# A change to a kernel

A Trainium2 kernel in Tile. Each change is traced through the code before it is run; then its result is given, and at the end why.

## The inputs

From the reference program:

~~~python
D_MODEL = 2048
BATCH = 1
SEQ = 256
DEPTH = 2
N_MEM = 256
EPS = 1e-6
SC_WIDTH = 1024
SC_KERNEL = 3
SSD_HEADS = 32
SSD_HEAD_DIM = 64
SSD_WIDTH = SSD_HEADS * SSD_HEAD_DIM
SSD_STATE = 128
SSD_GROUPS = 4
SSD_CONV = 4
SSD_CHUNK = 128
SSD_CONV_DIM = SSD_WIDTH + 2 * SSD_GROUPS * SSD_STATE
DT_MIN = 0.001
DT_MAX = 0.1
MLA_HEADS = 16
MLA_Q_RANK = 768
MLA_KV_RANK = 512
MLA_NOPE = 128
MLA_ROPE = 64
MLA_V = 128
MLA_WIDTH = MLA_HEADS * MLA_V
ROPE_THETA = 10000.0
Q_BLOCK = 128
MEM_HEADS = 4
MEM_HEAD_DIM = 128
MEM_WIDTH = MEM_HEADS * MEM_HEAD_DIM
EVEN_SPLITS = (SC_WIDTH, SC_WIDTH, SC_WIDTH, SC_WIDTH,
               SSD_WIDTH, SSD_CONV_DIM, SSD_HEADS, MEM_WIDTH, MEM_WIDTH)
EVEN_IN = sum(EVEN_SPLITS)
EVEN_OUT = SC_WIDTH + SSD_WIDTH + MEM_WIDTH
ODD_SPLITS = (MLA_Q_RANK, MLA_KV_RANK, MLA_ROPE, MLA_WIDTH, MEM_WIDTH, MEM_WIDTH)
ODD_IN = sum(ODD_SPLITS)
ODD_OUT = MLA_WIDTH + MEM_WIDTH
kernel_name = "hybrid_shortconv_ssd_mla_memory"
~~~

The reference program's inputs, by name, type and shape:

~~~text
x: float32 [1, 256, 2048]
mem: float32 [1, 256, 2048]
positions: int32 [1, 256]
mem_norm_w: float32 [2048]
norm0_w: float32 [2048]
w_in0: float32 [2048, 10272]
sc_conv_w: float32 [3, 1024]
ssd_conv_w: float32 [4, 3072]
ssd_conv_b: float32 [3072]
ssd_dt_bias: float32 [32]
ssd_a_log: float32 [32]
ssd_d: float32 [32]
ssd_norm_w: float32 [2048]
mem_k0: float32 [2048, 512]
mem_v0: float32 [2048, 512]
w_out0: float32 [3584, 2048]
norm1_w: float32 [2048]
w_in1: float32 [2048, 4416]
mla_q_norm_w: float32 [768]
mla_kv_norm_w: float32 [512]
mla_w_uq: float32 [768, 3072]
mla_w_ukv: float32 [512, 4096]
mem_k1: float32 [2048, 512]
mem_v1: float32 [2048, 512]
w_out1: float32 [2560, 2048]
final_norm_w: float32 [2048]
~~~

## The kernel

This version passes the check below. Parts that the changes do not touch are left out, as marked.

~~~python
from contextlib import ExitStack
import numpy as np
import concourse.bass as bass
import concourse.tile as tile
from concourse import mybir
from concourse.masks import make_identity
from concourse._compat import with_exitstack
F32 = mybir.dt.float32
F32R = mybir.dt.float32r
BF16 = mybir.dt.bfloat16
I32 = mybir.dt.int32
AF = mybir.ActivationFunctionType
ALU = mybir.AluOpType
AX = mybir.AxisListType
P = 128
T = 256
D = 2048
EPS = 1e-6
NEG = -1.0e30
MAGIC = 12582912.0
SPLIT_AHEAD = 2
LOAD_AHEAD = 2
SUB = 1024
RAW = 2048
N_SLOTS = 51
_COLS = {}
_NCOL = 0
# ... lines 28 to 31 left out
_SSD_B = 16
_SSD_C = 20
# ... lines 34 to 39 left out
    for _ in range(5):
# ... lines 41 to 45 left out
class _Stream:
    def __init__(self, nc, pool, raw_bufs, w_bufs):
        self.nc, self.pool, self.raw_bufs, self.w_bufs = nc, pool, raw_bufs, w_bufs
        self.units, self.subs, self.raws = [], [], []
        self.n_load = self.n_split = 0
    def add(self, src, step, kts, mm, post, name, sub=SUB):
        n = src.shape[1]
        assert n == step * kts
        ui = len(self.units)
        first = len(self.subs)
        off = 0
        while off < n:
            ln = min(RAW, n - off)
            ri = len(self.raws)
            self.raws.append(dict(src=src[:, off:off + ln], n=ln, name=f"{name}r{off}"))
            so = 0
            while so < ln:
                sl = min(sub, ln - so)
                self.subs.append(dict(raw=ri, off=so, n=sl, k0=(off + so) // step, step=step, name=f"{name}_{off + so}"))
                so += sl
            off += ln
        self.units.append(dict(first=first, last=len(self.subs), kts=kts, mm=mm, post=post, name=name))
    def _load(self, upto):
        while self.n_load < min(upto, len(self.raws)):
            r = self.raws[self.n_load]
            t = self.pool.tile([P, RAW], F32, name=f"raw_{r['name']}", tag="raw", bufs=self.raw_bufs)
# ... lines 72 to 80 left out
    def _split(self, upto):
        while self.n_split < min(upto, len(self.subs)):
# ... lines 83 to 86 left out
            h = self.pool.tile([P, SUB], F32R, name=f"wh_{s['name']}", tag="wh", bufs=self.w_bufs)
            l = self.pool.tile([P, SUB], F32R, name=f"wl_{s['name']}", tag="wl", bufs=self.w_bufs)
# ... lines 89 to 92 left out
    def prefetch(self):
        self._load(LOAD_AHEAD)
    def run(self):
        live = []
        for u in self.units:
            acc = None
            for si in range(u["first"], u["last"]):
                s = self.subs[si]
                self._split(si + 1 + min(SPLIT_AHEAD, 2 * si))
                self._load(s["raw"] + 1 + LOAD_AHEAD)
                st = s["step"]
                for kk in range(s["n"] // st):
                    k = s["k0"] + kk
                    acc = u["mm"](acc, k, k == 0, k == u["kts"] - 1,
                                  s["h"][:, kk * st:(kk + 1) * st], s["l"][:, kk * st:(kk + 1) * st])
                live = [g for g in live if next(g, self) is not self]
            g = u["post"](acc)
            if g is not None and next(g, self) is not self:
                live.append(g)
        while live:
            live = [g for g in live if next(g, self) is not self]
@with_exitstack
def trunk_kernel(ctx, tc, a, out):
    nc = tc.nc
    V, A, G, PE = nc.vector, nc.scalar, nc.gpsimd, nc.tensor
    cst = ctx.enter_context(tc.tile_pool(name="cst", bufs=1))
    slot = ctx.enter_context(tc.tile_pool(name="slot", bufs=N_SLOTS))
    wp = ctx.enter_context(tc.tile_pool(name="wp", bufs=1))
    tp = ctx.enter_context(tc.tile_pool(name="tp", bufs=2))
    pmm = ctx.enter_context(tc.tile_pool(name="pmm", bufs=3, space=bass.MemoryType.PSUM))
    pat = ctx.enter_context(tc.tile_pool(name="pat", bufs=3, space=bass.MemoryType.PSUM))
    pyy = ctx.enter_context(tc.tile_pool(name="pyy", bufs=2, space=bass.MemoryType.PSUM))
    def S(name, dt=F32):
        return slot.tile([P, 512], dt, name=name, tag="s")
    def tmp(name, tag, bufs=2, shape=(P, T), dt=F32):
        return tp.tile(list(shape), dt, name=name, tag=tag, bufs=bufs)
    stream = _Stream(nc, wp, 3, 4)
    ups = []
    for i in range(3):
        u_ = cst.tile([P, T + 4], F32, name=f"up{i}")
        G.memset(u_[:, 0:3], 0.0)
        ups.append(u_)
    def next_up():
        ups.append(ups.pop(0))
        return ups[-1]
    warm = cst.tile([P, 1], F32, name="warm")
    V.memset(warm, 0.0)
    A.activation(warm, warm, AF.Tanh)
    cols = cst.tile([P, _NCOL], F32, name="cols")
    A.dma_start(cols, a["cols"])
    def col(name, i=0, n=P):
        return cols[:n, _COLS[name] + i:_COLS[name] + i + 1]
    c0 = _COLS["cv_w"]
    G.tensor_scalar(cols[:, c0:c0 + 120], cols[:, c0:c0 + 120], 0.5, None, ALU.mult)
    ident = cst.tile([P, P], F32, name="ident")
    make_identity(nc, ident)
    identb = cst.tile([P, P], BF16, name="identb")
    G.tensor_copy(identb, ident)
    ones = cst.tile([P, P], F32, name="ones")
    G.memset(ones, 1.0)
    dbc = cst.tile([P, 32], F32, name="dbc")
    A.dma_start(dbc, a["ssd_d"].partition_broadcast(P))
    mask_qk = cst.tile([P, P], BF16, name="mask_qk")
    G.memset(mask_qk, 0.0)
    G.affine_select(out=mask_qk, in_=mask_qk, compare_op=ALU.is_ge, fill=NEG, base=0, pattern=[[-1, P]],
                    channel_multiplier=1)
    mask_kq = cst.tile([P, 2, P], BF16, name="mask_kq")
    G.memset(mask_kq, 0.0)
    G.affine_select(out=mask_kq, in_=mask_kq, compare_op=ALU.is_ge, fill=NEG, base=0, pattern=[[0, 2], [1, P]],
                    channel_multiplier=-1)
    sel = cst.tile([64, 32], F32R, name="sel")
    G.tensor_copy(sel[0:32], ident[0:32, 0:32])
    G.tensor_copy(sel[32:64], ident[32:64, 32:64])
    perm = cst.tile([P, 4, 32], F32, name="perm")
    for i in range(4):
        G.tensor_copy(perm[:, i, :], ident[:, (i ^ 1) * 32:(i ^ 1) * 32 + 32])
    perm = perm.rearrange("p a b -> p (a b)")
    dram = ctx.enter_context(tc.tile_pool(name="dram", bufs=1, space=bass.MemoryType.DRAM))
    x1d = [dram.tile([P, 4 * T], F32, name=f"x1d{g}") for g in range(4)]
    def rsqrt(ssq, n, out):
        m = ssq.shape[1]
        v = tmp("nv", "nv", 2, (P, 4))[:, :m]
        V.tensor_scalar(v, ssq, 1.0 / n, EPS, ALU.mult, ALU.add)
        f = tmp("nf", "nf", 2, (P, 4))[:, :m]
        V.tensor_copy(f, v.bitcast(I32))
        V.tensor_scalar(f, f, -0.5, 1597463007.0, ALU.mult, ALU.add)
        yi = tmp("ni", "ni", 2, (P, 4), I32)[:, :m]
        V.tensor_copy(yi, f)
        y = yi.bitcast(F32)
        for i in range(4):
            V.tensor_tensor(f, y, y, ALU.mult)
            V.scalar_tensor_tensor(f, f, -0.5, v, ALU.mult, ALU.mult)
            nxt = out if i == 3 else tmp("ny", "ny", 3, (P, 4))[:, :m]
            V.scalar_tensor_tensor(nxt, f, 1.5, y, ALU.add, ALU.mult)
            y = nxt
    def rcol(accs, n, name):
        pc = pat.tile([P, 2], F32, name=f"{name}_pc", tag="at")
        for i in range(2):
            for k, acc in enumerate(accs):
                PE.matmul(pc[:, i:i + 1], acc[:, i * P:(i + 1) * P], ones[:, 0:1], start=k == 0, stop=k == len(accs) - 1)
        r = tmp(f"{name}_r", "rcol", 3, (P, 2))
        rsqrt(pc, n, r)
        return r
    def rbcast(r, name, tag="rb", bufs=2):
        pb = pat.tile([P, T], F32, name=f"{name}_pb", tag="at")
        for i in range(2):
            dg = tmp("dg", "dg", 2, (P, P))
            V.tensor_scalar(dg, ident, r[:, i:i + 1], None, ALU.mult)
            PE.matmul(pb[:, i * P:(i + 1) * P], ones, dg, start=True, stop=True)
        rb = tmp(name, tag, bufs)
        A.copy(rb, pb)
        return rb
    def hl(dst, src):
        A.copy(dst[:, 0:T], src)
        V.tensor_tensor(dst[:, T:2 * T], src, dst.bitcast(F32)[:, 0:T], ALU.subtract)
    def mm_st(x, m=P):
        def f(ps, k, first, last, wh, wl):
            if ps is None:
                ps = pmm.tile([P, 512], F32, name="ps_mm", tag="mm")
            PE.matmul(ps[:m], wh, x[k], start=first, stop=False)
            PE.matmul(ps[:m, 0:T], wl, x[k][:, 0:T], start=False, stop=last)
            return ps
        return f
    def mm_tm(x):
        def f(ps, k, first, last, wh, wl):
            if ps is None:
                ps = [pmm.tile([P, 512], F32, name=f"ps_tm{i}", tag="mm") for i in range(2)]
            for i in range(2):
                h, l = x[k][:, i * P:(i + 1) * P], x[k][:, T + i * P:T + (i + 1) * P]
                PE.matmul(ps[i], h, wh, start=first, stop=False)
                PE.matmul(ps[i], h, wl, start=False, stop=False)
                PE.matmul(ps[i], l, wh, start=False, stop=last)
            return ps
        return f
    def ev(ps, dst, m=P, scale=None):
        s1 = tmp("s1", "s1", 3)
        if scale is None:
            A.copy(s1[:m], ps[:m, T:2 * T])
            V.tensor_tensor(dst, ps[:m, 0:T], s1[:m], ALU.add)
        else:
            A.mul(s1[:m], ps[:m, T:2 * T], scale)
            V.scalar_tensor_tensor(dst, ps[:m, 0:T], scale, s1[:m], ALU.mult, ALU.add)
    def silu(zh, name, dst=None):
        th = tmp(f"{name}_th", "th", 2)
        A.activation(th, zh, AF.Tanh)
        zs = tmp(name, "zs", 2) if dst is None else dst
        V.scalar_tensor_tensor(zs, th, 1.0, zh, ALU.add, ALU.mult)
        return zs
    memx = []
    x0 = []
    def load_mem(at):
        if at % 1024 == 0:
            i = at // 1024
            memx.append(S(f"memx{i}"))
            nc.sync.dma_start(memx[i], a["memT"][:, 2 * i * T:(2 * i + 2) * T])
    stream.hook = load_mem
    def load_x():
        for i in range(8):
            x0.append(S(f"x0_{i}"))
            nc.sync.dma_start(x0[i], a["xT"][:, 2 * i * T:(2 * i + 2) * T])
    class _Lazy:
        def __init__(self, n, ahead, make):
            self.t, self.n, self.ahead, self.make = [], n, ahead, make
        def __getitem__(self, k):
            while len(self.t) < min(self.n, k + 1 + self.ahead):
                self.t.append(self.make(len(self.t)))
            return self.t[k]
    st = {}
    def make_mem(k):
        src = memx[k // 2][:, (k % 2) * T:(k % 2 + 1) * T]
        t = S(f"memHL{k}", F32R)
        A.activation(t[:, 0:T], src, AF.Copy, scale=col("mem_g", k))
        V.scalar_tensor_tensor(t[:, T:2 * T], src, col("mem_g", k), t.bitcast(F32)[:, 0:T], ALU.mult, ALU.subtract)
        if k % 2 == 1:
            sq = S("msq")
            G.tensor_tensor(sq, memx[k // 2], memx[k // 2], ALU.mult)
            if k == 1:
                st["macc"] = sq
            else:
                G.tensor_tensor(st["macc"], st["macc"], sq, ALU.add)
        return t
    memHL = _Lazy(16, 2, make_mem)
    hHL = []
    def x_norm():
        acc = S("xacc")
        for i in range(8):
            if i == 0:
                load_x()
                A.square(acc, x0[i])
            else:
                sq = S("sq2")
                A.square(sq, x0[i])
                G.tensor_tensor(acc, acc, sq, ALU.add)
        for _ in range(4):
            yield
        rc = rcol([acc[:, 0:T], acc[:, T:2 * T]], D, "r0")
        yield
        r0 = rbcast(rc, "r0b")
        for k in range(16):
            hn = tmp("hn", "hn", 2)
            V.scalar_tensor_tensor(hn, x0[k // 2][:, (k % 2) * T:(k % 2 + 1) * T], col("g0", k), r0, ALU.mult, ALU.mult)
            hh = S(f"h{k}", F32R)
            hl(hh, hn)
            hHL.append(hh)
    kT = {}
    vm = {}
    def rope_tables():
        rs_ = [S(f"rp{i}") for i in range(3)]
        R_ = lambda i: rs_[i // 2][:, (i % 2) * T:(i % 2 + 1) * T]
        pi_ = S("posi", I32)[:, 0:T]
        nc.sync.dma_start(pi_, a["pos"].partition_broadcast(P))
        ang = R_(0)
        V.tensor_copy(ang, pi_)
        yield
        G.tensor_scalar(ang, ang, col("inv"), None, ALU.mult)
        aH = S("angH", F32R)[:, 0:T]
        V.tensor_copy(aH, ang)
        aL = R_(1)
        aHf = aH.bitcast(F32)
        G.tensor_tensor(aL, ang, aHf, ALU.subtract)
        cs = _inv_2pi_pieces()
        f = R_(2)
        G.tensor_scalar(f, aHf, cs[4], None, ALU.mult)
        t1, t2 = R_(3), R_(4)
        for src, i, rnd in ((aL, 3, 0), (aHf, 3, 0), (aL, 2, 0), (aHf, 2, 1), (aL, 1, 1), (aHf, 1, 1), (aL, 0, 1), (aHf, 0, 1)):
            G.tensor_scalar(t1, src, cs[i], None, ALU.mult)
            if rnd:
                G.tensor_scalar(t2, t1, MAGIC, None, ALU.add)
                G.tensor_scalar(t2, t2, MAGIC, None, ALU.subtract)
                G.tensor_tensor(t1, t1, t2, ALU.subtract)
            G.tensor_tensor(f, f, t1, ALU.add)
            yield
            yield
        G.tensor_scalar(t2, f, MAGIC, None, ALU.add)
        G.tensor_scalar(t2, t2, MAGIC, None, ALU.subtract)
        G.tensor_tensor(f, f, t2, ALU.subtract)
        yield
        V.tensor_scalar(f, f, 0.4999999, -0.4999999, ALU.min, ALU.max)
        sn = cst.tile([P, T], F32, name="sinT")
        cs_ = cst.tile([P, T], F32, name="cosT")
        A.activation(sn, f, AF.Sin, scale=2 * np.pi)
        A.activation(t1, f, AF.Sin, scale=np.pi)
        G.tensor_scalar(sn, sn, col("sgn"), None, ALU.mult)
        G.tensor_tensor(t1, t1, t1, ALU.mult)
        G.tensor_scalar(cs_, t1, -2.0, 1.0, ALU.mult, ALU.add)
        st["sin"], st["cos"] = sn, cs_
    def mem_norm():
        acc = st["macc"]
        rc = rcol([acc[:, 0:T], acc[:, T:2 * T]], D, "rmc")
        st["rmc"] = rc
        yield
        st["rm"] = rbcast(rc, "rm", "rm", 1)
    def put_k(l, j, ps):
        if j % 2 == 0:
            kT[l, j // 2] = S(f"kT{l}_{j}")
        k = kT[l, j // 2][:, (j % 2) * T:(j % 2 + 1) * T]
        ev(ps, k)
        return k
    def post_k0(pss):
        ks = [put_k(0, j, ps) for j, ps in enumerate(pss)]
        yield from x_norm()
        yield
        yield from mem_norm()
        yield
        for k in ks:
            V.tensor_tensor(k, k, st["rm"], ALU.mult)
    def post_k1(j):
        def f(ps):
            k = put_k(1, j, ps)
            V.tensor_tensor(k, k, st["rm"], ALU.mult)
        return f
    def post_v(l):
        def f(ps):
            vm[l] = []
            for i in range(2):
                v = S(f"vm{l}_{i}")
                A.mul(v, ps[i], st["rmc"][:, i:i + 1])
                vm[l].append(v)
        return f
    def mm_k0(pss, k, first, last, wh, wl):
        if pss is None:
            pss = [(pmm if i < 2 else pyy).tile([P, 512], F32, name=f"ps_k0{i}", tag="mm" if i < 2 else "py") for i in range(4)]
        for i in range(4):
            PE.matmul(pss[i], wh[:, i * P:(i + 1) * P], memHL[k], start=first, stop=False)
            PE.matmul(pss[i][:, 0:T], wl[:, i * P:(i + 1) * P], memHL[k][:, 0:T], start=False, stop=last)
        return pss
    stream.add(a["wk0"][0], 512, 16, mm_k0, post_k0, "wk0", sub=512)
    stream.add(a["wv0"][0], 512, 16, mm_tm(memHL), post_v(0), "wv0")
    for j in range(4):
        stream.add(a["wk1"][j], P, 16, mm_st(memHL), post_k1(j), f"wk1_{j}")
    stream.add(a["wv1"][0], 512, 16, mm_tm(memHL), post_v(1), "wv1")
    yHL = {}
    def post_dt(ps):
        ds = [S(f"dts{i}") for i in range(3)]
        D_ = lambda i, n=T: ds[i // 2][0:32, (i % 2) * T:(i % 2) * T + n]
# ... lines 388 to 390 left out
        na = D_(1)
        V.scalar_tensor_tensor(na, v, -1.0, v, ALU.mult, ALU.min)
        u = D_(2)
        A.activation(u, na, AF.Exp)
# ... lines 395 to 404 left out
        V.scalar_tensor_tensor(q, q, 2.0, u, ALU.mult, ALU.mult)
        dt = D_(2)
        V.scalar_tensor_tensor(dt, v, 0.0, q, ALU.max, ALU.add)
        na_ = tmp("nega", "nega", 1, (32, 1))
        A.activation(na_, col("a_log", 0, 32), AF.Exp)
        dA = D_(0)
        V.tensor_scalar(dA, dt, na_, -1.0, ALU.mult, ALU.mult)
        ac = D_(3)
        for c in range(2):
            V.tensor_tensor_scan(ac[:, c * P:(c + 1) * P], ones[:32], dA[:, c * P:(c + 1) * P], 0.0, ALU.mult, ALU.add)
        e1 = D_(4, P)
        A.activation(e1, ac[:, P:T], AF.Exp)
        acHL = S("acHL", F32R)[0:64, 0:384]
        lo = S("aclo")[0:32, 0:384]
        A.copy(acHL[0:32, 0:T], ac)
        A.copy(acHL[0:32, T:384], e1)
        V.tensor_tensor(lo[:, 0:T], ac, acHL.bitcast(F32)[0:32, 0:T], ALU.subtract)
        V.tensor_tensor(lo[:, T:384], e1, acHL.bitcast(F32)[0:32, T:384], ALU.subtract)
        A.copy(acHL[32:64, :], lo)
        de = D_(1, P)
        A.activation(de, ac[:, 0:P], AF.Exp, bias=ac[:, P - 1:P], scale=-1.0)
        V.tensor_tensor(de, de, dt[:, 0:P], ALU.mult)
        yield
        yield
        yield
        yield
        yield
        yield
        pt = pat.tile([P, 160], F32, name="pt_dt", tag="at")
        for i, src in enumerate((ac[:, 0:P], ac[:, P:T], dt[:, 0:P], dt[:, P:T], de)):
            PE.transpose(pt[:, i * 32:(i + 1) * 32], src, ident[:32, :32])
        nac = cst.tile([P, 64], F32, name="nac")
        A.mul(nac, pt[:, 0:64], -1.0)
        dtt = cst.tile([P, 96], F32, name="dtt")
        A.copy(dtt, pt[:, 64:160])
        st["acHL"], st["nac"], st["dtt"] = acHL, nac, dtt
    def conv(up, j, taps, wname, dst, bias=None):
        if bias is None:
            V.tensor_scalar(dst, up[:, taps - 1:taps - 1 + T], col(wname, j * taps + taps - 1), None, ALU.mult)
        else:
            V.tensor_scalar(dst, up[:, taps - 1:taps - 1 + T], col(wname, j * taps + taps - 1), bias, ALU.mult, ALU.add)
        for t in range(taps - 2, -1, -1):
            V.scalar_tensor_tensor(dst, up[:, t:t + T], col(wname, j * taps + t), dst, ALU.mult, ALU.add)
    def conv_silu(ps, j, dst):
        up = next_up()
        ev(ps, up[:, 3:3 + T])
        c = tmp("cv", "ta", 2)
        conv(up, j, 4, "cv_w", c, col("cv_b", j))
        th = tmp("cth", "th", 2)
        A.activation(th, c, AF.Tanh)
        V.scalar_tensor_tensor(dst, th, 1.0, c, ALU.add, ALU.mult)
    Bt, Ct, cbT, Btok = {}, {}, {}, {}
    def post_B(g):
        def f(ps):
            if g % 2 == 0:
                Bt[g] = S(f"Bt{g}")
                Bt[g + 1] = Bt[g][:, T:2 * T]
                Bt[g] = Bt[g][:, 0:T]
            conv_silu(ps, _SSD_B + g, Bt[g])
            yield
            yield
            pt = pat.tile([P, P], F32, name="ptB", tag="at")
            PE.transpose(pt, Bt[g][:, 0:P], ident)
            if g == 0:
                Bk = S("Btok")
                for i in range(4):
                    Btok[i] = Bk[:, i * P:(i + 1) * P]
            A.copy(Btok[g], pt)
        return f
    def post_C(g):
        def f(ps):
            if g % 2 == 0:
                Ct[g] = S(f"Ct{g}")
                Ct[g + 1] = Ct[g][:, T:2 * T]
                Ct[g] = Ct[g][:, 0:T]
                cbT[g] = S(f"cbT{g}")
                cbT[g + 1] = cbT[g][:, T:2 * T]
                cbT[g] = cbT[g][:, 0:T]
            conv_silu(ps, _SSD_C + g, Ct[g])
            yield
            yield
            pc = pat.tile([P, T], F32, name="pcb", tag="at")
            for c in range(2):
                PE.matmul(pc[:, c * P:(c + 1) * P], Bt[g][:, c * P:(c + 1) * P], Ct[g][:, c * P:(c + 1) * P],
                          start=True, stop=True)
            A.copy(cbT[g], pc)
        return f
    def post_xs(j):
        def f(ps):
            g, jj = j // 4, j % 4
            if jj == 0:
                st["py"] = [pyy.tile([P, 512], F32, name=f"py{g}_{c}", tag="py") for c in range(2)]
                st["xsd"] = [S(f"xsd{g}_{c}") for c in range(2)]
            py, xsd = st["py"], st["xsd"]
            xs = tmp("xs", "xs", 2)
            conv_silu(ps, j, xs)
            ms, css = [], []
            dtt = st["dtt"]
            for hh in range(2):
                h = 2 * j + hh
                pb = pat.tile([P, 384], F32, name="pb", tag="at")
                PE.matmul(pb, sel[:, h:h + 1].to_broadcast([64, P]), st["acHL"], start=True, stop=False)
                PE.matmul(pb[:, 0:T], identb, mask_kq.rearrange("p a b -> p (a b)"), start=False, stop=True)
                m = tmp("m", "m", 4)
                for c in range(2):
                    A.activation(m[:, c * P:(c + 1) * P], pb[:, c * P:(c + 1) * P], AF.Exp,
                                 bias=st["nac"][:, c * 32 + h:c * 32 + h + 1])
                G.tensor_tensor(m, m, cbT[g], ALU.mult)
                cs = tmp("cs", "cs", 4, (P, P))
                V.tensor_tensor(cs, pb[:, T:384], Ct[g][:, P:T], ALU.mult)
                ms.append(m)
                css.append(cs)
            yield
            yield
            pt = pat.tile([P, 2, 2, 64], F32, name="ptx", tag="at")
            for c in range(2):
                PE.transpose(pt[:, c].rearrange("p h d -> p (h d)"), xs[:, c * P:(c + 1) * P], ident)
            xd = tmp("xd", "xd", 2, (P, 2, 2, 64))
            bc = lambda ap: ap.unsqueeze(2).to_broadcast([P, 2, 64])
            for c in range(2):
                V.tensor_tensor(xd[:, c], pt[:, c], bc(dtt[:, c * 32 + 2 * j:c * 32 + 2 * j + 2]), ALU.mult)
                V.tensor_tensor(xsd[c][:, jj * P:(jj + 1) * P].rearrange("p (h d) -> p h d", h=2), pt[:, c],
                                bc(dbc[:, 2 * j:2 * j + 2]), ALU.mult)
            xe = tmp("xe", "xe", 2, (P, 2, 64))
            V.tensor_tensor(xe, pt[:, 0], bc(dtt[:, 64 + 2 * j:64 + 2 * j + 2]), ALU.mult)
            yield
            pse = pat.tile([P, P], F32, name="pse", tag="at")
            PE.matmul(pse, Btok[g], xe.rearrange("p h d -> p (h d)"), start=True, stop=True)
            se = tmp("se", "se", 2, (P, P))
            A.copy(se, pse)
            for hh in range(2):
                o = slice(jj * P + hh * 64, jj * P + hh * 64 + 64)
                PE.matmul(py[0][:, o], ms[hh][:, 0:P], xd[:, 0, hh, :], start=True, stop=True)
                PE.matmul(py[1][:, o], ms[hh][:, P:T], xd[:, 1, hh, :], start=True, stop=False)
                PE.matmul(py[1][:, o], css[hh], se[:, hh * 64:(hh + 1) * 64], start=False, stop=True)
        return f
    def post_z(g):
        def f(ps):
            py, xsd = st["py"], st["xsd"]
            zs = []
            for c in range(2):
                th = S("zth")
                A.activation(th, ps[c], AF.Tanh, scale=0.5)
                V.scalar_tensor_tensor(th, th, 1.0, ps[c], ALU.add, ALU.mult)
                zs.append(th)
            yield
            yield
            ssq_ = tmp("gss", "gss", 2, (P, 2))
            for c in range(2):
                V.tensor_tensor(xsd[c], py[c], xsd[c], ALU.add)
                V.scalar_tensor_tensor(xsd[c], xsd[c], 0.5, zs[c], ALU.mult, ALU.mult)
                A.activation(zs[c], xsd[c], AF.Square, accum_out=ssq_[:, c:c + 1])
            rg = tmp("grg", "grg", 2, (P, 2))
            rsqrt(ssq_, 512, rg)
            for c in range(2):
                V.tensor_scalar(xsd[c], xsd[c], rg[:, c:c + 1], None, ALU.mult)
            yield
            yield
            for i in range(2):
                pt = pat.tile([P, 2, T], F32, name="ptg", tag="at")
                for e in range(2):
                    for c in range(2):
                        PE.transpose(pt[:, e, c * P:(c + 1) * P], xsd[c][:, (2 * i + e) * P:(2 * i + e + 1) * P], ident)
                for e in range(2):
                    jj = 4 * g + 2 * i + e
                    t = S(f"yb{jj}", F32R)
                    yHL[jj] = t
                    A.activation(t[:, 0:T], pt[:, e], AF.Copy, scale=col("ssd_g", jj))
                    V.scalar_tensor_tensor(t[:, T:2 * T], pt[:, e], col("ssd_g", jj), t.bitcast(F32)[:, 0:T],
                                           ALU.mult, ALU.subtract)
        return f
    def attn_mem(l, j, q, key):
        k = kT[l, j // 2][:, (j % 2) * T:(j % 2 + 1) * T]
        ps = pat.tile([P, 2, T], F32, name="ps_s", tag="at")
# ... lines 579 to 581 left out
        V.tensor_reduce(nm, ps, AX.X, ALU.max, negate=True)
# ... lines 583 to 591 left out
        pt = pat.tile([P, 2, T], F32, name="ps_pt", tag="at")
        for i in range(2):
            for b in range(2):
                PE.transpose(pt[:, b, i * P:(i + 1) * P], p[:, i, b * P:(b + 1) * P], ident)
        pT = S("pT").rearrange("p (i t) -> p i t", t=T)
        V.tensor_copy(pT, pt)
        yield
        po = pyy.tile([P, T], F32, name="po", tag="py")
# ... lines 600 to 605 left out
    MS = 128 ** -0.5
    def post_mq0(j):
        def f(ps):
            q = tmp("q", "q", 3)
            ev(ps, q, scale=MS)
            yield
            yield from attn_mem(0, j, q, 16 + j)
        return f
    def post_mz0(j):
        def f(ps):
            zh = tmp("zh", "zh", 2)
            ev(ps, zh, scale=0.5)
            st["zm", 16 + j] = silu(zh, "zs")
        return f
    def post_scv(j):
        def f(ps):
            v = tmp("scv", "xs", 2)
            ev(ps, v)
            st["scv"] = v
            if j == 0:
                yield from rope_tables()
        return f
    def post_scc(ps):
        c = tmp("scc", "ta", 2)
        ev(ps, c)
        up = next_up()
        V.tensor_tensor(up[:, 3:3 + T], c, st["scv"], ALU.mult)
        st["up"] = up[:, 1:]
    def post_scb(j):
        def f(ps):
            b = tmp("scb", "ta", 2)
            ev(ps, b)
            cv = tmp("sccv", "yd", 2)
            conv(st["up"], j, 3, "sc_w", cv)
            V.tensor_tensor(cv, cv, b, ALU.mult)
            st["scy"] = cv
        return f
    def post_scz(j):
        def f(ps):
            zh = tmp("zh", "zh", 2)
            ev(ps, zh, scale=0.5)
            zs = silu(zh, "zs")
            t = tmp("sct", "hn", 2)
            V.tensor_tensor(t, st["scy"], zs, ALU.mult)
            yHL[20 + j] = S(f"ya{j}", F32R)
            hl(yHL[20 + j], t)
        return f
    w0 = a["w_in0"]
    stream.add(a["w_dt"], 32, 16, mm_st(hHL, 32), post_dt, "dt")
    xb0 = 32
    for g in range(4):
# ... lines 657 to 673 left out
        def f(ps):
            if j % 4 == 0:
                st["xr"] = [S(f"xr{j}_{i}") for i in range(2)]
                for i in range(2):
                    nc.sync.dma_start(st["xr"][i], a["xT"][:, (j + 2 * i) * T:(j + 2 * i + 2) * T])
            x = st["xr"][(j % 4) // 2][:, (j % 2) * T:(j % 2 + 1) * T]
            V.tensor_tensor(x, ps[:, 0:T], x, ALU.add)
            V.tensor_tensor(x, ps[:, T:2 * T], x, ALU.add)
            hh = S(f"h1_{j}", F32R)
            A.activation(hh[:, 0:T], x, AF.Copy, scale=col("g1", j))
            V.scalar_tensor_tensor(hh[:, T:2 * T], x, col("g1", j), hh.bitcast(F32)[:, 0:T], ALU.mult, ALU.subtract)
            h1.append(hh)
            if j % 2 == 1:
                A.dma_start(x1d[j // 4][:, (j % 4 - 1) * T:(j % 4 + 1) * T], st["xr"][(j % 4) // 2])
            if j == 0:
                st["xacc"] = tmp("x1acc", "gacc", 2)
                A.square(st["xacc"], x)
            else:
                sq = tmp("sq", "sq", 2)
                A.square(sq, x)
                G.tensor_tensor(st["xacc"], st["xacc"], sq, ALU.add)
            if j == 15:
                yield
                st["r1"] = rbcast(rcol([st["xacc"]], D, "x1"), "r1", "rm", 1)
        return f
    class _Y:
        def __getitem__(self, k):
            return yHL[k]
    for j in range(16):
        stream.add(a["w_out0"][j], P, 28, mm_st(_Y()), post_x1(j), f"wo0_{j}")
    def evr(ps, dst, m=P, scale=None):
        t = tmp("evr", "ta", 2)
        ev(ps, t[:m], m, scale)
        G.tensor_tensor(dst, t[:m], st["r1"][:m], ALU.mult)
    y1 = {}
    cHL = {"q": [], "kv": []}
    def post_c(which, j, n, gname):
        def f(ps):
            if j % 2 == 0:
                st["cr", which, j // 2] = S(f"cr{which}{j}")
            c = st["cr", which, j // 2][:, (j % 2) * T:(j % 2 + 1) * T]
            evr(ps, c)
            if j == 0:
                st["cacc"] = tmp("cacc", "gacc", 2)
                A.square(st["cacc"], c)
            else:
                sq = tmp("sq", "sq", 2)
                A.square(sq, c)
                G.tensor_tensor(st["cacc"], st["cacc"], sq, ALU.add)
            if j == n - 1:
                acc = st["cacc"]
                yield
                r = rbcast(rcol([acc], n * P, "c"), "rc")
                for i in range(n):
                    t = tmp("ct", "hn", 2)
                    V.scalar_tensor_tensor(t, st["cr", which, i // 2][:, (i % 2) * T:(i % 2 + 1) * T], col(gname, i), r,
                                           ALU.mult, ALU.mult)
                    hh = S(f"c{which}HL{i}", F32R)
                    hl(hh, t)
                    cHL[which].append(hh)
        return f
    def rope(src, dst):
        pr = pat.tile([P, T], F32, name="prope", tag="at")
        PE.matmul(pr, perm, src, start=True, stop=True)
        t = tmp("rop", "yd", 2)
        V.tensor_tensor(t, pr, st["sin"], ALU.mult)
        u = tmp("rop2", "xs", 2)
        G.tensor_tensor(u, src, st["cos"], ALU.mult)
        G.tensor_tensor(dst, t, u, ALU.add)
    def post_kr(ps):
        k = tmp("kr", "zh", 2)
        evr(ps, k)
        kr = cst.tile([P, T], F32, name="krot")
        yield
        rope(k, kr)
        st["kr"] = kr
    def post_mq1(j):
        def f(ps):
            q = tmp("q", "q", 3)
            evr(ps, q, scale=MS)
            yield
            yield from attn_mem(1, j, q, 100 + j)
        return f
    def post_mz1(j):
        def f(ps):
            zh = tmp("zh", "zh", 2)
            evr(ps, zh, scale=0.5)
            st["zm", 100 + j] = silu(zh, "zs")
        return f
    w1 = a["w_in1"]
    for j in range(6):
        stream.add(w1[j], P, 16, mm_st(h1), post_c("q", j, 6, "gq"), f"cq{j}")
    for j in range(4):
        stream.add(w1[6 + j], P, 16, mm_st(h1), post_c("kv", j, 4, "gkv"), f"ckv{j}")
    stream.add(w1[10], P, 16, mm_st(h1), post_kr, "kr")
    for j in range(4):
        stream.add(w1[27 + j], P, 16, mm_st(h1), post_mq1(j), f"mq1_{j}")
        stream.add(w1[31 + j], P, 16, mm_st(h1), post_mz1(j), f"mz1_{j}")
    AS = 192 ** -0.5
    def post_uqn(h):
        def f(ps):
            if h % 2 == 0:
                st["qnp"] = S(f"qn{h}")
            q = st["qnp"][:, (h % 2) * T:(h % 2 + 1) * T]
            ev(ps, q, scale=AS)
            st["qn", h] = q
        return f
    def post_uqr(i):
        def f(ps):
            q = tmp("uqr", "zh", 2)
            ev(ps, q, scale=AS)
            qr = tmp("uqrr", "q", 3)
            yield
            rope(q, qr)
            st["qr", i] = qr
        return f
    def post_uk(h, then):
        def f(ps):
            if h % 2 == 0:
                st["knp"] = S(f"kn{h}")
            k = st["knp"][:, (h % 2) * T:(h % 2 + 1) * T]
            ev(ps, k)
            st["kn", h] = k
            yield
            yield from then(h)
        return f
    def post_uv(g):
        def f(ps):
            st["v", g] = []
            for i in range(2):
                v = S(f"v{g}_{i}")
                A.copy(v, ps[i])
                st["v", g].append(v)
        return f
    def mla(h):
# ... lines 809 to 812 left out
        ps = pat.tile([P, 384], F32, name="ps_l", tag="at")
# ... lines 814 to 831 left out
        pt = pat.tile([P, 384], F32, name="ps_lt", tag="at")
# ... lines 833 to 837 left out
        po = pyy.tile([P, T], F32, name="pol", tag="py")
        v = st["v", h // 4]
        hs = slice((h % 4) * P, (h % 4 + 1) * P)
        PE.matmul(po, v[0][:, hs], pT[:, 0:T], start=True, stop=False)
        PE.matmul(po[:, P:T], v[1][:, hs], pT[:, T:384], start=False, stop=True)
        y = tmp("yl", "hn", 2)
        V.tensor_tensor(y, po, zs, ALU.mult)
        yHL[200 + h] = S(f"yl{h}", F32R)
        hl(yHL[200 + h], y)
    def post_zc(h):
        def f(ps):
            zh = tmp("zh", "zh", 2)
            evr(ps, zh, scale=0.5)
            if h % 2 == 0:
                st["zcp"] = S(f"zc{h}")
            st["zc", h] = silu(zh, "zs", dst=st["zcp"][:, (h % 2) * T:(h % 2 + 1) * T])
        return f
    for h in range(16):
        stream.add(w1[11 + h], P, 16, mm_st(h1), post_zc(h), f"zc{h}")
    for i in range(8):
        if i % 2 == 0:
            stream.add(a["w_uv"][i // 2], 512, 4, mm_tm(cHL["kv"]), post_uv(i // 2), f"uv{i}")
        stream.add(a["w_uqr"][i], P, 6, mm_st(cHL["q"]), post_uqr(i), f"uqr{i}")
        for h in (2 * i, 2 * i + 1):
            stream.add(a["w_uqn"][h], P, 6, mm_st(cHL["q"]), post_uqn(h), f"uqn{h}")
            stream.add(a["w_uk"][h], P, 4, mm_st(cHL["kv"]), post_uk(h, mla), f"uk{h}")
    x1t = [[None] * 4 for _ in range(2)]
    ssq = cst.tile([P, 2, 4], F32, name="ssq")
    class _Y1:
        def __getitem__(self, k):
            return yHL[100 + k] if k < 4 else yHL[200 + k - 4]
    def post_o(g):
        def f(ps):
            gfin = S(f"gf{g}")
            nc.sync.dma_start(gfin, a["gf"][:, g * 512:(g + 1) * 512].partition_broadcast(P))
            xts = []
            xg = [S(f"xg{g}_{i}") for i in range(2)]
            for i in range(2):
                nc.sync.dma_start(xg[i], x1d[g][:, 2 * i * T:(2 * i + 2) * T])
            for i in range(2):
                pt = pat.tile([P, 512], F32, name="pt_x", tag="at")
                for c in range(4):
                    PE.transpose(pt[:, c * P:(c + 1) * P], xg[c // 2][:, (c % 2) * T + i * P:(c % 2) * T + (i + 1) * P], ident)
                xt = S(f"x1t{g}_{i}")
                A.copy(xt, pt)
                xts.append(xt)
            for i in range(2):
                xt = xts[i]
                V.tensor_tensor(xt, ps[i], xt, ALU.add)
                jk = S("jk")
                A.activation(jk, xt, AF.Square, accum_out=ssq[:, i, g:g + 1])
                V.tensor_tensor(xt, xt, gfin, ALU.mult)
                x1t[i][g] = xt
            if g == 3:
                rf = tmp("rf", "rmc", 1, (P, 2))
                V.tensor_reduce(rf, ssq, AX.X, ALU.add)
                rsqrt(rf, D, rf)
                for i in range(2):
                    for gg in range(4):
                        xt = x1t[i][gg]
                        if gg % 2 == 0:
                            V.tensor_scalar(xt, xt, rf[:, i:i + 1], None, ALU.mult)
                        else:
                            A.mul(xt, xt, rf[:, i:i + 1])
                        (nc.sync if gg % 2 == 0 else A).dma_start(out[i * P:(i + 1) * P, gg * 512:(gg + 1) * 512], xt)
        return f
    for g in range(4):
        stream.add(a["w_out1"][g], 512, 20, mm_tm(_Y1()), post_o(g), f"wo1_{g}")
    stream.run()
def _pack_st(w):
    k, c = w.shape
    return np.ascontiguousarray(w.reshape(k // P, P, c // P, P).transpose(2, 1, 0, 3).reshape(c // P, P, k))
def _pack_tm(w):
    k, c = w.shape
    return np.ascontiguousarray(w.reshape(k // P, P, c // 512, 512).transpose(2, 1, 0, 3).reshape(c // 512, P, (k // P) * 512))
def _pack_x(x):
    t, d = x.shape
    return np.ascontiguousarray(x.T.reshape(d // P, P, t).transpose(1, 0, 2).reshape(P, (d // P) * t))
def _vec(v):
    return v.reshape(-1, P).T
def _inv_freq():
    return (10000.0 ** (-np.arange(32) / 32)).astype(np.float32)
def _layout(i):
# ... lines 921 to 927 left out
    wo0 = f("w_out0")
    wo1 = f("w_out1")
    def conv_cols(w):
        taps, c = w.shape
        return w.reshape(taps, c // P, P).transpose(2, 1, 0).reshape(P, (c // P) * taps)
    def pad(v):
        r = np.zeros((P, 1), np.float32)
        r[:v.shape[0], 0] = v
        return r
    cols = np.concatenate([
# ... lines 938 to 940 left out
        np.tile(_inv_freq(), 4)[:, None], np.tile(np.repeat(np.array([-1.0, 1.0], np.float32), 32), 2)[:, None]],
# ... lines 942 to 962 left out
def kernel(**inputs):
# ... lines 964 to 967 left out
    for name, v in _layout(inputs).items():
        arrays[f"in_{name}_dram"] = v
        args[name] = nc.dram_tensor(f"in_{name}_dram", v.shape, mybir.dt.from_np(v.dtype), kind="ExternalInput").ap()
    out = nc.dram_tensor("out_0_dram", (T, D), F32, kind="ExternalOutput").ap()
# ... lines 972 to 976 left out
~~~

## The check

Each version is built for the chip and then run in the instruction-level simulator with its race detector on. The run must end, and the outputs must be finite and agree with the reference within bounds. A version can fail by a data race, a semaphore race, a deadlock, NaN or inf, wrong values, a read of memory that it has not written, or a refusal by the build. The simulator fills memory that was never written with NaN and refuses most reads of bytes that still belong to an earlier tile. Tile gives a tile its slot at its first write; tiles of one tag take their slots in the order in which the code first writes them, while other ready work may be reordered; a deadlock over slots is found when the kernel is built. The race detector takes semaphore waits and drains, with what follows from them, as order. Queue order serves between TensorE's matmuls and transposes, except in the row-tile case below; on another engine it does not order a compute instruction's write after an earlier compute instruction's read, whatever the distance. It also counts as data races, when nothing orders them, two engines on one PSUM bank and 32-partition quadrant, reads included; two matmuls from different row tiles of one tiling mode into one bank and quadrant; and two Pool instructions in which different Q7 cores both read or both write the same 16 partitions, the cores being counted from each operand's start partition. A wait on an engine's compute instruction covers its earlier compute instructions. Most reads of SBUF or PSUM bytes last written under another tensor's name are refused, padding included.

## Change 1, to the kernel above

~~~diff
--- before.py
+++ after.py
@@ -179,10 +179,10 @@
         yi = tmp("ni", "ni", 2, (P, 4), I32)[:, :m]
         V.tensor_copy(yi, f)
         y = yi.bitcast(F32)
-        for i in range(4):
+        for i in range(3):
             V.tensor_tensor(f, y, y, ALU.mult)
             V.scalar_tensor_tensor(f, f, -0.5, v, ALU.mult, ALU.mult)
-            nxt = out if i == 3 else tmp("ny", "ny", 3, (P, 4))[:, :m]
+            nxt = out if i == 2 else tmp("ny", "ny", 3, (P, 4))[:, :m]
             V.scalar_tensor_tensor(nxt, f, 1.5, y, ALU.add, ALU.mult)
             y = nxt
     def rcol(accs, n, name):
@@ -273,27 +273,30 @@
         return t
     memHL = _Lazy(16, 2, make_mem)
     hHL = []
-    def x_norm():
+    def x_square():
         acc = S("xacc")
         for i in range(8):
             if i == 0:
-                load_x()
                 A.square(acc, x0[i])
             else:
                 sq = S("sq2")
                 A.square(sq, x0[i])
-                G.tensor_tensor(acc, acc, sq, ALU.add)
-        for _ in range(4):
-            yield
+                V.tensor_tensor(acc, acc, sq, ALU.add)
+        st["xacc"] = acc
+    def x_norm():
+        acc = st["xacc"]
         rc = rcol([acc[:, 0:T], acc[:, T:2 * T]], D, "r0")
         yield
         r0 = rbcast(rc, "r0b")
+        yield
         for k in range(16):
             hn = tmp("hn", "hn", 2)
             V.scalar_tensor_tensor(hn, x0[k // 2][:, (k % 2) * T:(k % 2 + 1) * T], col("g0", k), r0, ALU.mult, ALU.mult)
             hh = S(f"h{k}", F32R)
             hl(hh, hn)
             hHL.append(hh)
+            if k % 4 == 3:
+                yield
     kT = {}
     vm = {}
     def rope_tables():
@@ -306,7 +309,7 @@
         yield
         G.tensor_scalar(ang, ang, col("inv"), None, ALU.mult)
         aH = S("angH", F32R)[:, 0:T]
-        V.tensor_copy(aH, ang)
+        G.tensor_copy(aH, ang)
         aL = R_(1)
         aHf = aH.bitcast(F32)
         G.tensor_tensor(aL, ang, aHf, ALU.subtract)
@@ -327,11 +330,15 @@
         G.tensor_scalar(t2, t2, MAGIC, None, ALU.subtract)
         G.tensor_tensor(f, f, t2, ALU.subtract)
         yield
-        V.tensor_scalar(f, f, 0.4999999, -0.4999999, ALU.min, ALU.max)
+        G.tensor_scalar(f, f, 0.4999999, -0.4999999, ALU.min, ALU.max)
+        for _ in range(4):
+            yield
         sn = cst.tile([P, T], F32, name="sinT")
         cs_ = cst.tile([P, T], F32, name="cosT")
         A.activation(sn, f, AF.Sin, scale=2 * np.pi)
         A.activation(t1, f, AF.Sin, scale=np.pi)
+        yield
+        yield
         G.tensor_scalar(sn, sn, col("sgn"), None, ALU.mult)
         G.tensor_tensor(t1, t1, t1, ALU.mult)
         G.tensor_scalar(cs_, t1, -2.0, 1.0, ALU.mult, ALU.add)
@@ -350,12 +357,14 @@
         return k
     def post_k0(pss):
         ks = [put_k(0, j, ps) for j, ps in enumerate(pss)]
-        yield from x_norm()
+        x_square()
         yield
         yield from mem_norm()
         yield
         for k in ks:
             V.tensor_tensor(k, k, st["rm"], ALU.mult)
+        yield
+        yield from x_norm()
     def post_k1(j):
         def f(ps):
             k = put_k(1, j, ps)
@@ -372,6 +381,8 @@
     def mm_k0(pss, k, first, last, wh, wl):
         if pss is None:
             pss = [(pmm if i < 2 else pyy).tile([P, 512], F32, name=f"ps_k0{i}", tag="mm" if i < 2 else "py") for i in range(4)]
+        if k == 8:
+            load_x()
         for i in range(4):
             PE.matmul(pss[i], wh[:, i * P:(i + 1) * P], memHL[k], start=first, stop=False)
             PE.matmul(pss[i][:, 0:T], wl[:, i * P:(i + 1) * P], memHL[k][:, 0:T], start=False, stop=last)
@@ -414,12 +425,10 @@
             V.tensor_tensor_scan(ac[:, c * P:(c + 1) * P], ones[:32], dA[:, c * P:(c + 1) * P], 0.0, ALU.mult, ALU.add)
         e1 = D_(4, P)
         A.activation(e1, ac[:, P:T], AF.Exp)
-        acHL = S("acHL", F32R)[0:64, 0:384]
-        lo = S("aclo")[0:32, 0:384]
+        acHL = S("acHL", F32R)[0:64, 0:T]
+        lo = S("aclo")[0:32, 0:T]
         A.copy(acHL[0:32, 0:T], ac)
-        A.copy(acHL[0:32, T:384], e1)
         V.tensor_tensor(lo[:, 0:T], ac, acHL.bitcast(F32)[0:32, 0:T], ALU.subtract)
-        V.tensor_tensor(lo[:, T:384], e1, acHL.bitcast(F32)[0:32, T:384], ALU.subtract)
         A.copy(acHL[32:64, :], lo)
         de = D_(1, P)
         A.activation(de, ac[:, 0:P], AF.Exp, bias=ac[:, P - 1:P], scale=-1.0)
@@ -430,13 +439,13 @@
         yield
         yield
         yield
-        pt = pat.tile([P, 160], F32, name="pt_dt", tag="at")
-        for i, src in enumerate((ac[:, 0:P], ac[:, P:T], dt[:, 0:P], dt[:, P:T], de)):
+        pt = pat.tile([P, 192], F32, name="pt_dt", tag="at")
+        for i, src in enumerate((ac[:, 0:P], ac[:, P:T], dt[:, 0:P], dt[:, P:T], de, e1)):
             PE.transpose(pt[:, i * 32:(i + 1) * 32], src, ident[:32, :32])
         nac = cst.tile([P, 64], F32, name="nac")
         A.mul(nac, pt[:, 0:64], -1.0)
-        dtt = cst.tile([P, 96], F32, name="dtt")
-        A.copy(dtt, pt[:, 64:160])
+        dtt = cst.tile([P, 128], F32, name="dtt")
+        A.copy(dtt, pt[:, 64:192])
         st["acHL"], st["nac"], st["dtt"] = acHL, nac, dtt
     def conv(up, j, taps, wname, dst, bias=None):
         if bias is None:
@@ -495,25 +504,24 @@
             if jj == 0:
                 st["py"] = [pyy.tile([P, 512], F32, name=f"py{g}_{c}", tag="py") for c in range(2)]
                 st["xsd"] = [S(f"xsd{g}_{c}") for c in range(2)]
-            py, xsd = st["py"], st["xsd"]
-            xs = tmp("xs", "xs", 2)
+                st["xe"] = S(f"xe{g}")
+            py, xsd, xe = st["py"], st["xsd"], st["xe"]
+            xs = tmp("xs", "xs", 3)
             conv_silu(ps, j, xs)
-            ms, css = [], []
+            ms = []
             dtt = st["dtt"]
             for hh in range(2):
                 h = 2 * j + hh
-                pb = pat.tile([P, 384], F32, name="pb", tag="at")
+                pb = pat.tile([P, T], F32, name="pb", tag="at")
                 PE.matmul(pb, sel[:, h:h + 1].to_broadcast([64, P]), st["acHL"], start=True, stop=False)
-                PE.matmul(pb[:, 0:T], identb, mask_kq.rearrange("p a b -> p (a b)"), start=False, stop=True)
+                PE.matmul(pb, identb, mask_kq.rearrange("p a b -> p (a b)"), start=False, stop=True)
                 m = tmp("m", "m", 4)
                 for c in range(2):
                     A.activation(m[:, c * P:(c + 1) * P], pb[:, c * P:(c + 1) * P], AF.Exp,
                                  bias=st["nac"][:, c * 32 + h:c * 32 + h + 1])
                 G.tensor_tensor(m, m, cbT[g], ALU.mult)
-                cs = tmp("cs", "cs", 4, (P, P))
-                V.tensor_tensor(cs, pb[:, T:384], Ct[g][:, P:T], ALU.mult)
                 ms.append(m)
-                css.append(cs)
+            yield
             yield
             yield
             pt = pat.tile([P, 2, 2, 64], F32, name="ptx", tag="at")
@@ -525,18 +533,25 @@
                 V.tensor_tensor(xd[:, c], pt[:, c], bc(dtt[:, c * 32 + 2 * j:c * 32 + 2 * j + 2]), ALU.mult)
                 V.tensor_tensor(xsd[c][:, jj * P:(jj + 1) * P].rearrange("p (h d) -> p h d", h=2), pt[:, c],
                                 bc(dbc[:, 2 * j:2 * j + 2]), ALU.mult)
-            xe = tmp("xe", "xe", 2, (P, 2, 64))
-            V.tensor_tensor(xe, pt[:, 0], bc(dtt[:, 64 + 2 * j:64 + 2 * j + 2]), ALU.mult)
-            yield
-            pse = pat.tile([P, P], F32, name="pse", tag="at")
-            PE.matmul(pse, Btok[g], xe.rearrange("p h d -> p (h d)"), start=True, stop=True)
-            se = tmp("se", "se", 2, (P, P))
-            A.copy(se, pse)
+            V.tensor_tensor(xe[:, jj * P:(jj + 1) * P].rearrange("p (h d) -> p h d", h=2), pt[:, 0],
+                            bc(dtt[:, 64 + 2 * j:64 + 2 * j + 2]), ALU.mult)
+            yield
             for hh in range(2):
                 o = slice(jj * P + hh * 64, jj * P + hh * 64 + 64)
-                PE.matmul(py[0][:, o], ms[hh][:, 0:P], xd[:, 0, hh, :], start=True, stop=True)
-                PE.matmul(py[1][:, o], ms[hh][:, P:T], xd[:, 1, hh, :], start=True, stop=False)
-                PE.matmul(py[1][:, o], css[hh], se[:, hh * 64:(hh + 1) * 64], start=False, stop=True)
+                for c in range(2):
+                    PE.matmul(py[c][:, o], ms[hh][:, c * P:(c + 1) * P], xd[:, c, hh, :], start=True, stop=True)
+            if jj == 3:
+                pse = pat.tile([P, 512], F32, name="pse", tag="at")
+                PE.matmul(pse, Btok[g], xe, start=True, stop=True)
+                se = S(f"se{g}")
+                A.copy(se, pse)
+                yield
+                yo = pat.tile([P, 8, 64], F32, name="pyo", tag="at")
+                PE.matmul(yo.rearrange("p h d -> p (h d)"), Ct[g][:, P:T], se, start=True, stop=True)
+                yo_ = S(f"yo{g}")
+                V.tensor_tensor(yo_.rearrange("p (h d) -> p h d", h=8), yo,
+                                dtt[:, 96 + 8 * g:104 + 8 * g].unsqueeze(2).to_broadcast([P, 8, 64]), ALU.mult)
+                G.tensor_tensor(xsd[1], xsd[1], yo_, ALU.add)
         return f
     def post_z(g):
         def f(ps):
@@ -619,7 +634,7 @@
         return f
     def post_scv(j):
         def f(ps):
-            v = tmp("scv", "xs", 2)
+            v = tmp("scv", "xs", 3)
             ev(ps, v)
             st["scv"] = v
             if j == 0:
@@ -737,7 +752,7 @@
         PE.matmul(pr, perm, src, start=True, stop=True)
         t = tmp("rop", "yd", 2)
         V.tensor_tensor(t, pr, st["sin"], ALU.mult)
-        u = tmp("rop2", "xs", 2)
+        u = tmp("rop2", "xs", 3)
         G.tensor_tensor(u, src, st["cos"], ALU.mult)
         G.tensor_tensor(dst, t, u, ALU.add)
     def post_kr(ps):
@@ -866,21 +881,48 @@
     class _Y1:
         def __getitem__(self, k):
             return yHL[100 + k] if k < 4 else yHL[200 + k - 4]
+    def prep_o(g):
+        gfin = S(f"gf{g}")
+        nc.sync.dma_start(gfin, a["gf"][:, g * 512:(g + 1) * 512].partition_broadcast(P))
+        xg = [S(f"xg{g}_{i}") for i in range(2)]
+        for i in range(2):
+            nc.sync.dma_start(xg[i], x1d[g][:, 2 * i * T:(2 * i + 2) * T])
+        xts = []
+        for i in range(2):
+            pt = pat.tile([P, 512], F32, name="pt_x", tag="at")
+            for c in range(4):
+                PE.transpose(pt[:, c * P:(c + 1) * P], xg[c // 2][:, (c % 2) * T + i * P:(c % 2) * T + (i + 1) * P], ident)
+            xt = S(f"x1t{g}_{i}")
+            A.copy(xt, pt)
+            xts.append(xt)
+        st["o", g] = (gfin, xts)
+    def mm_o(g):
+        y1 = _Y1()
+        late = 12 if g == 3 else 20
+        held = []
+        def one(ps, i, k, first, last, wh, wl):
+            h, l = y1[k][:, i * P:(i + 1) * P], y1[k][:, T + i * P:T + (i + 1) * P]
+            PE.matmul(ps[i], h, wh, start=first, stop=False)
+            PE.matmul(ps[i], h, wl, start=False, stop=False)
+            PE.matmul(ps[i], l, wh, start=False, stop=last)
+        def f(ps, k, first, last, wh, wl):
+            if ps is None:
+                ps = [pmm.tile([P, 512], F32, name=f"ps_o{i}", tag="mm") for i in range(2)]
+            if k == 6:
+                prep_o(g)
+            one(ps, 0, k, first, last, wh, wl)
+            if k < late:
+                one(ps, 1, k, first, last, wh, wl)
+            else:
+                held.append((k, first, last, wh, wl))
+                if last:
+                    for e in held:
+                        one(ps, 1, *e)
+            return ps
+        return f
     def post_o(g):
         def f(ps):
-            gfin = S(f"gf{g}")
-            nc.sync.dma_start(gfin, a["gf"][:, g * 512:(g + 1) * 512].partition_broadcast(P))
-            xts = []
-            xg = [S(f"xg{g}_{i}") for i in range(2)]
-            for i in range(2):
-                nc.sync.dma_start(xg[i], x1d[g][:, 2 * i * T:(2 * i + 2) * T])
-            for i in range(2):
-                pt = pat.tile([P, 512], F32, name="pt_x", tag="at")
-                for c in range(4):
-                    PE.transpose(pt[:, c * P:(c + 1) * P], xg[c // 2][:, (c % 2) * T + i * P:(c % 2) * T + (i + 1) * P], ident)
-                xt = S(f"x1t{g}_{i}")
-                A.copy(xt, pt)
-                xts.append(xt)
+            gfin, xts = st["o", g]
             for i in range(2):
                 xt = xts[i]
                 V.tensor_tensor(xt, ps[i], xt, ALU.add)
@@ -888,21 +930,22 @@
                 A.activation(jk, xt, AF.Square, accum_out=ssq[:, i, g:g + 1])
                 V.tensor_tensor(xt, xt, gfin, ALU.mult)
                 x1t[i][g] = xt
-            if g == 3:
-                rf = tmp("rf", "rmc", 1, (P, 2))
-                V.tensor_reduce(rf, ssq, AX.X, ALU.add)
-                rsqrt(rf, D, rf)
-                for i in range(2):
-                    for gg in range(4):
-                        xt = x1t[i][gg]
-                        if gg % 2 == 0:
-                            V.tensor_scalar(xt, xt, rf[:, i:i + 1], None, ALU.mult)
+                if g == 3:
+                    rf = tmp("rf", "rf", 2, (P, 1))
+                    V.tensor_reduce(rf, ssq[:, i], AX.X, ALU.add)
+                    rsqrt(rf, D, rf)
+                    for gg in (3, 0, 1, 2):
+                        xo = x1t[i][gg]
+                        if gg == 2:
+                            G.tensor_scalar(xo, xo, rf, None, ALU.mult)
+                        elif gg == 0:
+                            A.mul(xo, xo, rf)
                         else:
-                            A.mul(xt, xt, rf[:, i:i + 1])
-                        (nc.sync if gg % 2 == 0 else A).dma_start(out[i * P:(i + 1) * P, gg * 512:(gg + 1) * 512], xt)
+                            V.tensor_scalar(xo, xo, rf, None, ALU.mult)
+                        (A if gg == 0 else nc.sync).dma_start(out[i * P:(i + 1) * P, gg * 512:(gg + 1) * 512], xo)
         return f
     for g in range(4):
-        stream.add(a["w_out1"][g], 512, 20, mm_tm(_Y1()), post_o(g), f"wo1_{g}")
+        stream.add(a["w_out1"][g], 512, 20, mm_o(g), post_o(g), f"wo1_{g}")
     stream.run()
 def _pack_st(w):
     k, c = w.shape
~~~

### Trace

1. Hunks in order.
- `rsqrt`: 3 Newton steps instead of 4; tag "ny".
- `x_square` split from `x_norm`; adds move to V; `st["xacc"]`; more yields around `hHL.append`.
- `rope_tables`: copy into F32R `aH` and the clamp move to G; 6 more yields.
- `post_k0`: new order; `mm_k0` calls `load_x()` at k == 8 (8 tiles of tag "s").
- `post_dt`: `acHL` shrinks to T columns; `pt_dt` 192 columns, `dtt` 128, `e1` transposed.
- `post_xs`: tag "xs" 3 bufs; `pb` T columns; "cs", "xe", "se" tags gone; two more yields, one of them only for jj == 3; `xe`, `se`, `yo_` in tag "s"; `pse`, `pyo` full banks of tag "at"; a G add into `xsd[1]`.
- `post_scv`, `rope`: bufs 3 for "xs".
- `prep_o`, `mm_o`: epilogue loads at k == 6; for g == 3 the `ps[1]` matmuls with k ≥ 12 are held; tags "wh", "wl".
- `post_o`: final norm per row block, tag "rf".

2. `_load`, `_split`, `post_dt`, `mla`, `attn_mem` and the unit order of layer 0 (lines 657 to 673) are partly left out.

3. Held matmuls, the sub numbers. `stream.add(a["w_out1"][g], 512, 20, ...)` gives 10240 columns, 5 raws of 2048, 10 subs of 1024. Each sub covers `s["n"] // st` = 2 values of k. Sub s holds k = 2s, 2s+1. For g = 0, 1, 2, `late` = 20, so `k < late` always holds and `held` stays empty. For g = 3, `late` = 12. Trip k = 11 (sub 5) issues both `one` calls. Trip k = 12 (sub 6) issues `one(ps, 0, ...)` and appends. Trips 13 to 18 do the same. Trip k = 19 (sub 9) issues `one(ps, 0, ...)`, appends, then replays k = 12..19 on `ps[1]`.

4. Do the held operands fit the slots? `stream = _Stream(nc, wp, 3, 4)` sets `w_bufs` = 4, and `_split` makes `h` with `tag="wh", bufs=self.w_bufs` and `l` likewise. The held entries name subs 6, 7, 8, 9: four "wh" tiles and four "wl" tiles. Sub 9 needs a slot before `one(ps, 0, 18, ...)`. It takes the slot of sub 5, whose last readers are the k = 11 matmuls, issued earlier and not held. Sub 8 takes that of sub 4, in the same way. `self._split(si + 1 + min(SPLIT_AHEAD, 2 * si))` looks two subs ahead, but `wo1_3` is the last unit and `min(upto, len(self.subs))` stops at sub 9. No fifth tile asks for a slot while four are held. The count is exactly 4 of 4, with no cycle.

5. PSUM flags of the held group. `ps[1]` is its own "mm" tile, a whole bank. It gets `start=first` at k = 0, adds to k = 11, then adds k = 12..19 with `stop=last` at 19. The `ps[0]` matmuls in between go to another bank. The transposes of `prep_o` go to `pat`. The Trainium skill, PSUM — Partial Sum Buffer, states that a first matmul clears bits only in the bank of its output, so the `ps[1]` bits stay set.

6. `hHL` readiness. `live` advances once per sub. `post_k0` runs to its first yield at the end of `wk0`. Advance 1 starts `mem_norm` and sets `st["rmc"]`; 2 sets `st["rm"]`; 3 scales `ks`; 4 runs `rcol`; 5 `rbcast`; 6 to 9 build four `h{k}` each. `wv0` has 8 subs and `wk1_0` 2, so `hHL` is full at the first sub of `wk1_0`, before unit "dt". `st["rmc"]` precedes `post_v(0)` (after advance 8) and `st["rm"]` precedes `post_k1(0)`. `x0` is filled at k = 8, before `x_square`. `st["xacc"]` is read at advance 4, long before `post_x1` reuses the key.

7. Tag "s" pressure, 51 slots. Around advance 9: 16 `memHL` (read until `wv1`), 16 `hHL`, up to 8 `x0`, 2 `kT`, 2 `vm`, `macc` and `xacc` already released: about 44. At k = 8 of `wk0`: at most 8 `memx`, 16 `memHL`, 8 `x0`, two `msq`: 34. In the SSD part `xe`, `se`, `yo_` add up to 3 short-lived tiles. The peak there depends on the unseen unit order and cannot be formed. In `wo1_3`: 20 `yHL`, 6 earlier `x1t`, 5 from `prep_o`, `jk`: about 33.

8. SBUF growth per partition. "xs" +1024 bytes, `dtt` +128, "rf" tiny. Removed: "cs" 4 × 512, "xe" 2 × 512, "se" 2 × 512 = 4096 bytes. Net use falls.

9. The off-chunk term. Old: `cs[n, t] = e1[h, t] * C[n, t]`, then `cs.T @ se`. New: `yo = Ct[g][:, P:T].T @ se` gives [t, 8 heads × 64], scaled by `dtt[:, 96 + 8g : 104 + 8g]`. `e1` is transpose i = 5, `pt` columns 160..191, so `dtt` columns 96..127 hold e1[t, h]. Heads of group g are 2j + hh = 8g..8g+7: g = 0 reads 96..103, g = 3 reads 120..127. `xe` column block jj·128 holds heads 2j, 2j+1, matching `xsd`. The algebra is unchanged. `pse` is 512 fp32, one bank.

10. Does the G add into `xsd[1]` come before `post_z`? The last xs generator yields once at its post. Advance 1 and 2 pass yields; 3 writes `xd`, `xsd`, `xe`; 4 issues the `py` matmuls and `pse` (all four `xe` blocks written, since earlier generators are ahead); 5 issues `yo` and the add. A z unit using `ps[c]` is of the two-bank kind, 16 × 512 columns, 8 subs, and `post_z` yields twice more before touching `xsd`. Five is below ten. The generators bind `py, xsd, xe` locally at entry, so a later group cannot swap them.

11. Rotating tags under the extra yield. An xs unit of 2048 columns has 2 subs. Generator j reads `xs` at advance 3, inside unit j+2, before post j+2: at most 2 or 3 live, 3 bufs. It reads `m` at advance 4, the last sub of unit j+2, which precedes post j+2. So only j and j+1 hold `m`: 4 of 4. `xd` lives from advance 3 to 4, 2 bufs. `py[c][:, o]` matmuls are single start/stop writes on disjoint columns, and a first matmul clears bits, not data.

12. GpSimd operands. `G.tensor_tensor(xsd[1], xsd[1], yo_, ...)`, the clamp on `f`, `G.tensor_copy(aH, ang)` and `G.tensor_scalar(xo, xo, rf, ...)` are all SBUF, 128 partitions from 0, so each core keeps its own 16 partitions. The F32R output on G is a 4-byte SBUF write. `yo` is read by V alone, as its single PSUM input. `rope_tables` grows to about 25 advances, far ahead of `post_kr`.

13. `post_o`, g = 3. Row i: `ssq[:, i, 0..3]` is complete once `accum_out` for g = 3 is issued, and `x1t[i][3] = xt` is set just above the reduce. `rsqrt(rf, D, rf)` with m = 1 reads `rf` into `v` first and writes it last. All eight output blocks are stored.

14. Accuracy of 3 steps. The magic seed is off by about 3.4e-2. The error goes as 1.5e²: 1.7e-3, 4.5e-6, 3e-11. That is below fp32 rounding.

15. Weighing. No fault follows from the printed lines. The riskiest access is the replay of subs 6 to 9, closed by `w_bufs` = 4 and `min(upto, len(self.subs))`. What remains open is the tag "s" peak in the SSD part, which could give a slot deadlock at build. The forecast is a pass.

Verdict before the run: it passes the check (chance of passing: 69 in 100).

### Result

The version passed the check.

## Why change 1 passed

A near version produced NaN or inf:

~~~text
NonfiniteError: dt.float32@pb_1792_set:[[256, 128], [1, 128]]_acted has 2689 nonfinite elements, 16.412353515625%
~~~

From that version to this one:

~~~diff
--- before.py
+++ after.py
@@ -157,4 +157,8 @@
     G.affine_select(out=mask_qk, in_=mask_qk, compare_op=ALU.is_ge, fill=NEG, base=0, pattern=[[-1, P]],
                     channel_multiplier=1)
+    mask_kq = cst.tile([P, 2, P], BF16, name="mask_kq")
+    G.memset(mask_kq, 0.0)
+    G.affine_select(out=mask_kq, in_=mask_kq, compare_op=ALU.is_ge, fill=NEG, base=0, pattern=[[0, 2], [1, P]],
+                    channel_multiplier=-1)
     sel = cst.tile([64, 32], F32R, name="sel")
     G.tensor_copy(sel[0:32], ident[0:32, 0:32])
@@ -510,12 +514,10 @@
                 h = 2 * j + hh
                 pb = pat.tile([P, T], F32, name="pb", tag="at")
-                PE.matmul(pb, sel[:, h:h + 1].to_broadcast([64, P]), st["acHL"], start=True, stop=True)
+                PE.matmul(pb, sel[:, h:h + 1].to_broadcast([64, P]), st["acHL"], start=True, stop=False)
+                PE.matmul(pb, identb, mask_kq.rearrange("p a b -> p (a b)"), start=False, stop=True)
                 m = tmp("m", "m", 4)
                 for c in range(2):
                     A.activation(m[:, c * P:(c + 1) * P], pb[:, c * P:(c + 1) * P], AF.Exp,
                                  bias=st["nac"][:, c * 32 + h:c * 32 + h + 1])
-                m3 = m.rearrange("p (c q) -> p c q", c=2)
-                G.affine_select(out=m3, in_=m3, compare_op=ALU.is_ge, fill=0.0, base=0, pattern=[[0, 2], [1, P]],
-                                channel_multiplier=-1)
                 G.tensor_tensor(m, m, cbT[g], ALU.mult)
                 ms.append(m)
~~~

The easiest place to break was the decay matrix in `post_xs`, where `pb` shrank to T columns and the mask matmul was rewritten. The selector matmul puts `ac[h, t]` in column t of every partition. The activation adds `nac` = −`ac[h, s]` for partition s. `dA = dt * na_ * -1` is never positive, so `ac` falls along a chunk and the exponent is positive for t < s. It overflows fp32 once it passes about 88. `PE.matmul(pb, identb, mask_kq..., start=False, stop=True)` adds `NEG` = −1e30 there before `AF.Exp`, so those entries become 0. The rule comes from the code: mask before the exponential.

The near version ended the group at the selector matmul and zeroed `m3` with `G.affine_select` after the exponential. Its message names `pb_1792`, 128 partitions by 128 columns, with the suffix `_acted`. In the printed code only `post_xs` names a tile `pb`, its row of T = 256 elements matches the step of 256, and the only instruction shown reading it is the `AF.Exp` activation over 128 columns. It counts 2689 nonfinite of 16384 elements, 16.4%, which is fewer than the 8128 positions with t < s; the message does not say where they lie. The run stopped at this nonfinite intermediate; whether the later select would have cleaned the output is not run.

The other tight spot, four held subs (6 to 9), fits `w_bufs` = 4 exactly: `wo1_3` is the last unit, so no fifth tile asks for a slot while four are held.

The trace in hindsight. Steps 3 and 4 decided the slot risk (subs 6 to 9, 4 of 4); steps 6, 9, 10 and 11 closed readiness, algebra and rotation. The trace listed `pb` in step 1 but never asked whether the mask matmul still precedes `AF.Exp`, the line the near version's failure turns on. Step 4 rested on the partly left-out `_split`; steps 7, 10 and 11 on the left-out unit order and sizes of layer 0. The result settles the open doubt of steps 7 and 15: tag "s" fits 51 slots. The F32R write on G in step 12 was accepted by the build; its rounding on a chip is not run.

To carry over. When a change reshapes a PSUM tile that feeds `AF.Exp` of a difference of cumulative sums, check that the causal mask is still added over all its columns before the exponential, since the masked half has positive exponents that can overflow.
